# A change to a kernel

A Trainium2 kernel in raw Bass. Each change is traced through the code before it is run; then its result is given, and at the end why.

## The inputs

From the reference program:

~~~python
D_MODEL = 1024
BATCH = 1
SEQ = 256
DEPTH = 2
GRID_W = 64
CTX_LEN = 256
N_MIXERS = 3
N_HEADS = 16
N_KV_HEADS = 4
HEAD_DIM = D_MODEL // N_HEADS
Q_PER_KV = N_HEADS // N_KV_HEADS
QKV_DIM = (N_HEADS + 2 * N_KV_HEADS) * HEAD_DIM
ATTN_SCALE = HEAD_DIM ** -0.5
ROPE_THETA = 10000.0
BLOCK_Q = 128
WINDOW = 128
NA_WIN_H = 8
NA_WIN_W = 16
N_GROUPS = 4
EXPERTS_PER_GROUP = 8
N_EXPERTS = N_GROUPS * EXPERTS_PER_GROUP
TOP_K_IN_GROUP = 2
EXPERT_HIDDEN = D_MODEL // 2
MOE_BLOCK = 128
NORM_EPS = 1e-6
NEG_INF = -1e30
N_A_LAYERS = (DEPTH + N_MIXERS - 1) // N_MIXERS
N_B_LAYERS = (DEPTH + N_MIXERS - 2) // N_MIXERS
N_C_LAYERS = DEPTH // N_MIXERS
CHUNK = 64
BRANCH_W = 512
N_BRANCH = 3
EPS = 1e-6
SG_BLOCK = 128
SG_GROUPS = 4
SG_GROUP_W = BRANCH_W // SG_GROUPS
MLA_HEADS = 8
MLA_NOPE = 64
MLA_ROPE = 32
MLA_QK = MLA_NOPE + MLA_ROPE
MLA_V = 64
MLA_Q_RANK = 256
MLA_KV_RANK = 128
Q_BLOCK = 128
GLA_HEADS = 4
GLA_DK = 64
GLA_DV = 128
GLA_GATE_RANK = 16
GLA_TAU = 16.0
def setup_inputs(seed=0):
    out = dict(first_inputs(seed))
    for name, value in second_inputs(seed + 1).items():
        if name != "x":
            out[name + "_2"] = value
    return out
def setup_inputs(seed=0):
    import zlib
    import numpy as np
    out = dict(_drawn_inputs(seed))
    spreads = {}
    factors = {'g_attn': 5.827,
     'sink_a': 8.0,
     'gq_b': 8.0,
     'gk_b': 8.0,
     'b_group': 7.531,
     'b_router': 4.623,
     'sg_ln_g_2': 8.0,
     'sg_ln_b_2': 8.0,
     'sg_b_2': 8.0,
     'mla_cq_g_2': 8.0,
     'mla_ckv_g_2': 8.0,
     'mla_q_g_2': 8.0,
     'mla_k_g_2': 8.0,
     'gla_b_gate_2': 2.77,
     'gla_o_g_2': 6.323}
    for name, (base, spread) in spreads.items():
        noise = np.random.default_rng([zlib.crc32(name.encode()), seed]).standard_normal(out[name].shape)
        drawn = base * np.exp(spread * noise) if base else spread * noise
        out[name] = __import__('jax').numpy.asarray(drawn.astype(out[name].dtype))
    for name, factor in factors.items():
        out[name] = (out[name] * factor).astype(out[name].dtype)
    return out
~~~

## The kernel

This version passes the check below. Parts that the changes do not touch are left out, as marked.

~~~python
from contextlib import ExitStack
import concourse.bass as bass
from concourse import mybir
F32 = mybir.dt.float32
I32 = mybir.dt.int32
BF16 = mybir.dt.bfloat16
ALU = mybir.AluOpType
ACT = mybir.ActivationFunctionType
AX = mybir.AxisListType.X
P = 128
D = 1024
KD = D // P
NT = 4
LAT = 2
# ... lines 15 to 19 left out
EPS = 1e-6
# ... lines 21 to 32 left out
MH, MN, MR, MV = 8, 64, 32, 64
# ... lines 34 to 46 left out
C_GATE = C_ZC + GH * GV
BRANCHES = 3
# ... lines 49 to 67 left out
    def due(sem, n=1):
        taken[sem.name] = (taken[sem.name] if sem.name in taken else 0) + n
        return taken[sem.name]
    def one(sem):
        given[sem.name] = so_far(sem) + 1
        return 1
    def so_far(sem):
        return given[sem.name] if sem.name in given else 0
    return due, one, so_far
def build(nc, t, out):
    ctx = ExitStack()
    with ctx:
# ... lines 80 to 90 left out
        big = sb("big", [P, ACTV])
# ... lines 92 to 100 left out
        def cut(a, n, *dims, parts=P):
            v = big[0:parts, a:a + n]
            if len(dims) == 2:
                return v.rearrange("p (a b) -> p a b", a=dims[0])
            if len(dims) == 3:
                return v.rearrange("p (a b c) -> p a b c", a=dims[0], b=dims[1])
            return v
        def X(tile):
            return xl[:, tile, :] if tile < LAT else xc[:, tile - LAT, :]
# ... lines 110 to 150 left out
        R0 = 6144
# ... lines 152 to 174 left out
        HT2 = cut(0, 2048, KD, LAT * P)
        PROJ = cut(2048, 2 * C_GATE, LAT, C_GATE)
        R0 = 2048 + 2 * C_GATE
        LNG, LNB, CQG, CKVG = rt(BW), rt(BW), rt(QR), rt(KVR)
# ... lines 179 to 184 stand in the diff
        WUQ, WUKV = rt(2 * MH * MQK, 2, MH * MQK), rt(MH * (MN + MV))
        KVR_ = rt(2 * MH * (MN + MV), LAT, MH * (MN + MV))
        QK, SQ = rt(2 * MH * MQK, 2 * MH, MQK), rt(2 * MH * MQK, 2 * MH, MQK)
        assert R0 <= ACTV
# ... lines 189 to 194 left out
        R0 = WORK
# ... lines 196 to 201 left out
        assert R0 <= ACTV
        YT = [rt(4 * LAT * P, 4, LAT * P) for _ in range(2)]
        assert R0 <= ACTV
        R0 = WORK + BRANCHES * D
# ... lines 206 to 209 left out
        after = (LAT + 1) * BRANCHES * D
        T1 = spare[:, after:after + 2048].rearrange("p (k n) -> p k n", k=4)
        S12 = cut(2048 + 2 * C_GATE, 1024, 2, 512)
        S34 = spare[:, after + 2048:after + 3072].rearrange("p (s n) -> p s n", s=2)
# ... lines 214 to 219 stand in the diff
        def col(n):
            nonlocal s0
            s0 += n
            return small[:, s0 - n:s0]
        ss, rstd = col(8), col(8)
# ... lines 225 to 236 left out
        MT = [[col(16).rearrange("p (k s) -> p k s", k=KD) for _ in range(2)] for _ in range(2)]
        gT = col(40).rearrange("p (l k) -> p l k", l=5)
        gain = col(16).rearrange("p (l k) -> p l k", l=2)
        rtot, rden = col(2), col(2)
        eps2 = col(1)
# ... lines 242 to 245 left out
        BANK_F = (banks[2], banks[7], banks[6])
        w_in = [sem(f"weights_slot{i}") for i in range(SLOTS + 2)]
        s_unitA, s_unitD = sem("unit_for_scalar"), sem("unit_for_vector")
        s_outA, s_outD = sem("unit_taken_by_scalar"), sem("unit_taken_by_vector")
# ... lines 250 to 252 left out
        s_sum, s_root = sem("mean_squares_ready"), sem("roots_ready")
# ... lines 254 to 264 left out
        s_ss = sem("norm_sum")
# ... lines 266 to 299 left out
        s_v = sem("vector_chain")
        s_a = sem("scalar_chain")
        s_p2 = sem("second_vectors_loaded")
        s_rtot = sem("inverse_root_of_rows")
        s_bg = sem("gate_bias_loaded")
        s_fin, s_finA, s_finD = sem("beside_unit_ready"), sem("beside_unit_taken_by_scalar"), sem("beside_unit_taken_by_vector")
        s_mix, s_paired, s_gate = sem("mixed_weights_ready"), sem("paired_rows_scaled"), sem("gate_rows_ready")
        s_sig, s_sgd, s_mask = sem("gates_opened"), sem("spatial_rows_gated"), sem("mask_rows_loaded")
        s_dp, s_da = sem("vector_result_for_tensor"), sem("vector_result_for_scalar")
        s_ad = sem("scalar_result_for_vector")
# ... lines 310 to 325 left out
        for layer in range(2):
# ... lines 327 to 339 left out
            moe_at.append(len(stream))
# ... lines 341 to 345 left out
        LAST_IN = (C_GATE - 6 * 512) // 2
        IN_CHUNKS = [(c * 512, 512) for c in range(6)] + [(6 * 512 + i * LAST_IN, LAST_IN) for i in range(2)]
        IN_ORDER = (0, 1, 3, 2, 4, 5, 6, 7)
        HALF = KD // 2
# ... lines 350 to 362 stand in the diff
        STEPS = [(m, k) for m in range(len(BESIDE)) for k in range(BESIDE[m][3])]
        ENDS = [sum(b[3] for b in BESIDE[:m + 1]) for m in range(len(BESIDE))]
        BY_SCALAR = [b[0] in ("unit", "a11b11") for b in BESIDE]
        SCALAR_PER = sum(BY_SCALAR)
        VECTOR_PER = len(BESIDE) - SCALAR_PER
        F_BANK, F_BEHIND = [], []
        for m in range(2 * len(BESIDE)):
# ... lines 370 to 376 stand in the diff
            elif g == IN_PAIRS and name == "s1t1":
                F_BANK.append(2)
            else:
                F_BANK.append(F_BANK[into[0]] if into else 1 - F_BANK[-1] if m else 0)
            held = [i for i in range(m) if F_BANK[i] == F_BANK[m]]
            F_BEHIND.append(held[-1] if held else None)
        def beside_taken(n):
            layer, m = n // len(BESIDE), n % len(BESIDE)
            if BY_SCALAR[m]:
                return s_finA, layer * SCALAR_PER + sum(BY_SCALAR[:m + 1])
            return s_finD, layer * VECTOR_PER + m + 1 - sum(BY_SCALAR[:m + 1])
        def beside_index(layer, name, g):
            return layer * len(BESIDE) + [b[0:2] for b in BESIDE].index((name, g))
        def ended(a, b):
# ... lines 391 to 398 stand in the diff
                    kind, c = PAIRED[g][1 if name == "s3t3" else 0]
                    RELEASED.append((kind, layer, c))
        for layer in range(2):
            for c, n in [IN_CHUNKS[i] for i in IN_ORDER]:
# ... lines 403 to 455 left out
        def fill_items():
            items = [(q, k) for q in (1, 2, 3) for k in range(KD)]
# ... lines 458 to 466 left out
        marks = {}
        def quarters(layer, g):
            x, y, cols = PAIRED[g]
            vx, vy = (slot_view(slot_of[at[kind, layer, c]])[:, 0:KD * cols].rearrange("p (k n) -> p k n", k=KD)
                      for kind, c in (x, y))
            return vx[:, 0:4, :], vy[:, 0:4, :], vx[:, 4:8, :], vy[:, 4:8, :], cols
        def pair_rows(g):
            cols = PAIRED[g][2]
            if PAIRED[g][0][0] == "in":
                a = PAIRED[g][0][1]
                return [[PROJ[:, tile, a + c * cols:a + (c + 1) * cols] for c in range(2)] for tile in range(LAT)]
            a = PAIRED[g][0][1] * 512
# ... lines 479 to 485 stand in the diff
        def _(pe):
            due, one, so_far = counters()
            count = {"A": 0, "D": 0}
            o_units = [0]
            rings = {"A": (BANK_A, s_unitA, s_outA), "D": (BANK_D, s_unitD, s_outD)}
            def unit(which):
                bk, _, out_s = rings[which]
                n = count[which]
                count[which] += 1
                if n >= len(bk):
                    pe.wait_ge(out_s, n - len(bk) + 1)
                return bk[n % len(bk)] if "second" not in marks or which == "D" else bank_a(n)
            def taken(which):
                if count[which]:
                    pe.wait_ge(rings[which][2], count[which])
# ... lines 501 to 519 left out
            nc.tensor.transpose(unit("A")[:, 0:7 * KD], CROWS, ident[0:7 * KD, 0:7 * KD]).then_inc(s_unitA, 1)
# ... lines 521 to 879 left out
                    ins = nc.tensor.matmul(banks[6][:, 128:128 + 32 * n], C("before"), MS[:, a:b, :].rearrange("p t e -> p (t e)"),
                                           start=False, stop=True, skip_group_check=True)
# ... lines 882 to 917 left out
            def beside(layer, steps):
                for _ in range(steps):
                    m, k = STEPS[made[0] % len(STEPS)]
                    n = layer * len(BESIDE) + m
                    made[0] += 1
                    name, g, tile, ks = BESIDE[m]
                    u = BANK_F[F_BANK[n]]
                    if k == 0 and F_BEHIND[n] is not None:
                        pe.wait_ge(*beside_taken(F_BEHIND[n]))
                    if name == "unit":
                        c, cols = IN_CHUNKS[g]
                        w, at_ = weights(("in", layer, c))
                        ins = nc.tensor.matmul(u[:, 0:cols], HT2[:, k, tile * P:(tile + 1) * P],
                                               w[:, 0:KD * cols].rearrange("p (k n) -> p k n", k=KD)[:, k, :],
                                               start=(k == 0), stop=(k == ks - 1))
                        last_use[at_] = (s_fin, n + 1)
                    else:
                        x, y = (at[kind, layer, c] for kind, c in PAIRED[g][0:2])
                        b11, b12, b21, b22, cols = quarters(layer, g)
                        if k == 0 and name in ("a11b11", "a12b21"):
                            pe.wait_ge(w_in[slot_of[x]], 16 * arrival[x])
                        if k == 0 and name == "s4b22":
# ... lines 940 to 954 stand in the diff
                            last_use[y] = (s_fin, beside_index(layer, "s3t3", g) + 1)
                    if k == ks - 1:
                        ins.then_inc(s_fin, 1)
            def in_unit(layer, i, tile):
                c0, n = IN_CHUNKS[i]
                w, at_ = weights(("in", layer, c0))
                w = w[:, 0:KD * n].rearrange("p (k n) -> p k n", k=KD)
                u = unit("A")
                for k in range(KD):
                    ins = nc.tensor.matmul(u[:, 0:n], HT2[:, k, tile * P:(tile + 1) * P], w[:, k, :],
                                           start=(k == 0), stop=(k == KD - 1))
                ins.then_inc(s_unitA, 1)
                release(at_, "A")
                marks["in", layer, i, tile] = count["A"]
            def spatial(tile):
                pe.wait_ge(s_dp, due(s_dp))
# ... lines 971 to 975 left out
            def latents_turn(tile):
                pe.wait_ge(s_dp, due(s_dp))
# ... lines 978 to 990 left out
            def heads_turn():
                pe.wait_ge(s_dp, due(s_dp))
# ... lines 993 to 1006 left out
            def branch(layer, n, turned_at):
                pe.wait_ge(s_outA, turned_at)
# ... lines 1009 to 1021 left out
            rows_at = {}
            def rows_turn(layer, tile):
                pe.wait_ge(s_xr, 3 * NT + LAT + (tile + 1 if layer == 0 else 2 * LAT + tile + 1))
                turn_rows(X(tile), "AD")
                rows_at[tile] = count["A"], count["D"]
            def rows_turned(tile):
                pe.wait_ge(s_outA, rows_at[tile][0])
                pe.wait_ge(s_outD, rows_at[tile][1])
            last_block(1, (0,))
            last_block(1, (1,), (0,))
            rows_turn(0, 0)
# ... lines 1033 to 1045 stand in the diff
                    ins = nc.tensor.transpose(u[:, g * P:(g + 1) * P], SGW[:, g, :], ident)
                ins.then_inc(s_unitD, 1)
                for tile in range(LAT):
                    in_unit(layer, 3, tile)
                spatial(0)
                in_unit(layer, 2, 0)
                spatial(1)
                turned_at = latents_turn(0)
                in_unit(layer, 2, 1)
                pe.wait_ge(s_outA, turned_at)
# ... lines 1056 to 1059 left out
                pe.wait_ge(s_outA, turned_at)
# ... lines 1061 to 1065 left out
                for tile in range(LAT):
                    units = {}
                    n = P * (tile + 1)
                    for s in range(MH + 2):
# ... lines 1070 to 1073 left out
                        if 1 <= s <= MH:
                            h = s - 1
                            pe.wait_ge(s_outA, units[h])
# ... lines 1077 to 1095 left out
                            beside(layer, POINTS["heads"][tile])
# ... lines 1097 to 1176 left out
        def _(act):
            due, one, so_far = counters()
            count = {"A": 0}
# ... lines 1180 to 1197 left out
            def modulated_to_ht(layer, tiles):
                shift, scale = MT[layer]
                for tile in tiles:
                    u = take()
                    for k in range(4):
                        s = tile // LAT
                        ins = nc.scalar.activation(HT[:, k, tile * P:(tile + 1) * P], u[:, k * P:(k + 1) * P], ACT.Identity,
                                                   scale=scale[:, k, s:s + 1], bias=shift[:, k, s:s + 1])
# ... lines 1206 to 1211 left out
            for layer in range(2):
# ... lines 1213 to 1247 left out
                def probabilities(u):
# ... lines 1249 to 1253 left out
                    for r in range(2):
                        pr = PR[u % 3][:, r, :]
                        for i in range(2 if hh is None else 1):
                            n = 256 if hh is None else 512
                            h = 4 * g + 2 * (i if hh is None else hh) + r
                            ins = nc.scalar.activation(pr[:, i * n:(i + 1) * n], sc[r][:, i * n:(i + 1) * n], ACT.Exp,
                                                       bias=nm[:, h:h + 1], accum_out=rs[:, h:h + 1])
# ... lines 1261 to 1339 left out
            def ht2_out(tile, scale=None):
# ... lines 1341 to 1346 left out
                ins.then_inc(s_outA, 1)
            def sum_and_root(tile):
                act.wait_ge(s_xr, due(s_xr))
                nc.scalar.activation(junk[:, :], X(tile), ACT.Square, accum_out=ss[:, tile:tile + 1]).then_inc(s_a, one(s_a))
                act.wait_ge(s_a, so_far(s_a))
                nc.scalar.activation(rden[:, tile:tile + 1], ss[:, tile:tile + 1], ACT.Sqrt, scale=1.0 / D, bias=eps).then_inc(s_ss, 1)
            def weighted_sum(tile):
                act.wait_ge(s_xr, due(s_xr))
                nc.scalar.activation(junk[:, :], KVR_[:, tile, :], ACT.Square, accum_out=ss[:, 2 + tile:3 + tile]).then_inc(s_a, one(s_a))
                act.wait_ge(s_a, so_far(s_a))
                act.sem_inc(s_ss, 1)
            steps = [0]
            def beside(layer, n):
                first, steps[0] = steps[0], steps[0] + n
                for i in ended(first, steps[0]):
                    name, g, tile, _ = BESIDE[i % len(BESIDE)]
                    if name == "unit":
                        c, cols = IN_CHUNKS[g]
                        act.wait_ge(s_fin, i + 1)
                        nc.scalar.activation(PROJ[:, tile, c:c + cols], BANK_F[F_BANK[i]][:, 0:cols], ACT.Copy,
                                             scale=rtot[:, tile:tile + 1]).then_inc(s_finA, 1)
                    if name == "a11b11":
                        cols = PAIRED[g][2]
                        act.wait_ge(s_fin, i + 1)
                        nc.scalar.activation(ZS[:, 0, :] if g == IN_PAIRS else pair_rows(g)[1][0], BANK_F[F_BANK[i]][:, 0:cols], ACT.Copy).then_inc(s_finA, 1)
                    if name == "a12b21" and g == 1:
                        act.wait_ge(*beside_taken(beside_index(layer, "a22t4", 0)))
                        for tile in range(LAT):
                            v = PROJ[:, tile, IN_CHUNKS[6][0]:C_GATE]
                            nc.scalar.activation(v, v, ACT.Copy, scale=rtot[:, tile:tile + 1]).then_inc(s_paired, 1)
            def in_out(i, tile):
                c0, n = IN_CHUNKS[i]
                u = take()
                copy_out(PROJ[:, tile, c0:c0 + n], u[:, 0:n], rtot[:, tile:tile + 1])
# ... lines 1381 to 1390 left out
                    v = GS[tile][:, n * D:(n + 1) * D]
                    nc.scalar.activation(v, v, ACT.Sigmoid).then_inc(s_sig, 1)
            def branch_out(n):
                for tile in range(LAT):
# ... lines 1395 to 1418 stand in the diff
                in_out(3, 1)
                roots(hrs[:, 0:2])
                in_out(2, 0)
                roots(hrs[:, 0:2])
                latents_out(0)
                in_out(2, 1)
                act.wait_ge(s_outA, count["A"])
# ... lines 1426 to 1428 left out
                beside(layer, POINTS["rows"][0])
                roots(hrs[:, 0:2 * MH])
                beside(layer, POINTS["rows"][1])
                act.wait_ge(*beside_taken(beside_index(layer, "unit", 4) + 1))
                silu_rows(C_ZB)
                for tile in range(LAT):
                    n = P * (tile + 1)
                    for h in range(MH):
                        u = take()
                        act.wait_ge(s_max, due(s_max))
                        nc.scalar.activation(PR2[:, h % 2, 0:n], u[:, 0:n], ACT.Exp, bias=nm[:, h:h + 1], scale=MQK ** -0.5,
                                             accum_out=rs[:, h:h + 1]).then_inc(s_outA, 1)
                        beside(layer, POINTS["heads"][tile])
                act.wait_ge(s_paired, LAT * (layer + 1))
                silu_rows(C_ZC)
                for tile in range(LAT):
# ... lines 1445 to 1448 left out
                    nc.scalar.activation(LX[:, 0:256], LX[:, 0:256], ACT.Exp, scale=-1.0).then_inc(s_a, one(s_a))
                    act.wait_ge(s_a, so_far(s_a))
                    nc.scalar.activation(LX[:, 0:256], LX[:, 0:256], ACT.Ln, bias=1.0).then_inc(s_ad, 1)
# ... lines 1452 to 1456 left out
                    nc.scalar.activation(dec[0:GK, :], dec[0:GK, :], ACT.Exp).then_inc(s_ad, 1)
# ... lines 1458 to 1461 left out
                    beside(layer, POINTS["states"][tile])
# ... lines 1463 to 1468 left out
                open_gates(layer, 2)
                branch_out(2)
                for tile in range(LAT):
                    ht2_out(tile)
# ... lines 1473 to 1480 stand in the diff
            V = nc.vector
            count = {"D": 0}
            def take():
                count["D"] += 1
                dve.wait_ge(s_unitD, count["D"])
                return BANK_D[(count["D"] - 1) % len(BANK_D)]
            mark_at = [0]
            def mark():
                mark_at[0] = (mark_at[0] + 1) % 8
                return marks_col[:, mark_at[0]:mark_at[0] + 1]
            def note(sem):
                dve.wait_ge(s_outD, so_far(s_outD))
                V.memset(mark(), 0.0).then_inc(sem, one(sem))
            def bc(v, *shape):
                return v.to_broadcast(list(shape))
            def inverse_root(dst):
                dve.wait_ge(s_root, due(s_root))
                V.reciprocal(dst, dst).then_inc(s_v, one(s_v))
                dve.wait_ge(s_v, so_far(s_v))
            def ada_columns(layer):
                shift, scale = MT[layer]
# ... lines 1502 to 1508 left out
            def filled(q):
                dve.wait_ge(s_adak, marks["ada", q])
# ... lines 1511 to 1513 left out
                V.memset(mark(), 0.0).then_inc(s_ada, one(s_ada))
# ... lines 1515 to 1521 left out
            def x_there(tiles, s_there):
                dve.wait_ge(s_there, 16)
                for tile in tiles:
                    V.memset(ss[:, tile:tile + 1], 0.0).then_inc(s_xr, one(s_xr))
# ... lines 1526 to 1534 left out
            def normalized(tile):
                dve.wait_ge(s_ss, due(s_ss))
                V.reciprocal(rstd[:, tile:tile + 1], ss[:, tile:tile + 1]).then_inc(s_v, one(s_v))
# ... lines 1538 to 1540 left out
            def modulated_half(layer, tile):
                shift, scale = MT[layer]
# ... lines 1543 to 1896 left out
                    V.tensor_copy(mask16[:, 0, :], C("before"))
# ... lines 1898 to 2038 left out
            def ht2_out(tile, scale=None):
# ... lines 2040 to 2043 left out
                else:
                    V.tensor_tensor(dst, src, bc(scale[:, 4:8].unsqueeze(2), P, 4, P), ALU.mult).then_inc(s_outD, one(s_outD))
            def weighted(tile):
                V.tensor_tensor(KVR_[:, tile, :], X(tile), GF, ALU.mult).then_inc(s_xr, one(s_xr))
                dve.wait_ge(s_xr, so_far(s_xr))
            def inverse(dst, src):
                dve.wait_ge(s_ss, due(s_ss))
                V.reciprocal(dst, src).then_inc(s_v, one(s_v))
                dve.wait_ge(s_v, so_far(s_v))
            V.tensor_tensor(gain[:, 0, :], gT[:, 2, :], gT[:, 3, :], ALU.mult)
            V.tensor_copy(gain[:, 1, :], gT[:, 4, :]).then_inc(s_v, one(s_v))
# ... lines 2055 to 2072 stand in the diff
                V.tensor_reduce(dst, SQF[:, 1024:1024 + n], AX, ALU.add).then_inc(s_v, one(s_v))
                dve.wait_ge(s_v, so_far(s_v))
            steps = [0]
            def beside(layer, n):
                first, steps[0] = steps[0], steps[0] + n
                for i in ended(first, steps[0]):
                    name, g, _, _ = BESIDE[i % len(BESIDE)]
                    if name in ("unit", "a11b11"):
                        continue
                    if g == IN_PAIRS:
                        dve.wait_ge(s_fin, i + 1)
                        out_rows(layer, name, BANK_F[F_BANK[i]])
# ... lines 2085 to 2090 stand in the diff
                        dve.wait_ge(*beside_taken(beside_index(layer, "a11b11", g)))
                        V.tensor_tensor(z11, u, z21, ALU.add).then_inc(s_finD, 1)
                        mixed_weights(layer, g, 2)
                    if name == "s1t1":
                        V.tensor_tensor(z22, u, z21, ALU.add).then_inc(s_finD, 1)
                        mixed_weights(layer, g, 3)
                    if name == "s2t2":
                        V.tensor_tensor(z12, u, z21, ALU.add).then_inc(s_finD, 1)
                        mixed_weights(layer, g, 4)
                    if name == "s4b22":
                        dve.wait_ge(*beside_taken(beside_index(layer, "s2t2", g)))
                        V.tensor_tensor(z12, u, z12, ALU.add).then_inc(s_finD, 1)
                        gate_rows(layer, g - 1, 0)
                    if name == "s3t3":
                        V.tensor_tensor(z22, u, z22, ALU.add).then_inc(s_finD, 1)
                        gate_rows(layer, g - 1, 1)
                    if name == "a22t4":
                        V.tensor_tensor(z21, u, z21, ALU.add).then_inc(s_finD, 1)
                        mixed_weights(layer, g + 1, 1)
                        if g + 1 == IN_PAIRS:
                            for tile in range(LAT):
                                gate_rows(layer, g, tile)
            def out_rows(layer, name, u):
# ... lines 2114 to 2117 left out
                if name == "s2t2":
                    dve.wait_ge(*beside_taken(beside_index(layer, "a11b11", IN_PAIRS)))
                    V.tensor_tensor(ZS[:, 1, :], u, ZS[:, 0, :], ALU.add).then_inc(s_finD, 1)
                if name == "s1t1":
                    V.tensor_tensor(ZS[:, 2, :], u, ZS[:, 0, :], ALU.add).then_inc(s_finD, 1)
                    dve.wait_ge(*beside_taken(beside_index(layer, "s1t1", IN_PAIRS)))
                    done(V.tensor_tensor(x0, x0, ZS[:, 0:2, :], ALU.add))
                if name == "a12b21":
                    V.tensor_tensor(x0[:, 0, :], u, x0[:, 0, :], ALU.add).then_inc(s_finD, 1)
                    done(V.tensor_tensor(x1, x1, ZS[:, 0:3:2, :], ALU.add))
                if name == "s4b22":
                    V.tensor_tensor(x0[:, 1, :], u, x0[:, 1, :], ALU.add).then_inc(s_finD, 1)
                    V.memset(mark(), 0.0).then_inc(s_xr, one(s_xr))
                if name == "s3t3":
                    V.tensor_tensor(x1[:, 1, :], u, x1[:, 1, :], ALU.add)
                    V.tensor_tensor(x1[:, 0, :], u, x1[:, 0, :], ALU.add).then_inc(s_finD, 1)
                    dve.wait_ge(*beside_taken(beside_index(layer, "s3t3", IN_PAIRS)))
                if name == "a22t4":
                    V.tensor_tensor(x1[:, 0, :], u, x1[:, 0, :], ALU.add).then_inc(s_finD, 1)
                    dve.wait_ge(*beside_taken(beside_index(layer, "a22t4", IN_PAIRS)))
                    V.memset(mark(), 0.0).then_inc(s_xr, one(s_xr))
            def out_weights(layer, which):
                b11, b12, b21, b22, cols = quarters(layer, IN_PAIRS)
                if which == 1:
                    dve.wait_ge(s_unitA, marks["branched", layer])
# ... lines 2143 to 2145 left out
                else:
                    dve.wait_ge(s_mix, so_far(s_mix))
                dst, a, b = ((T1, b12, b11), (T2, b22, T1), (T3, b22, b12), (T4, b21, T2))[which - 1]
                V.tensor_tensor(dst, a, b, ALU.subtract).then_inc(s_mix, one(s_mix))
            def merged_rows(layer):
                dve.wait_ge(s_outA, marks["merged_turned", layer])
                V.tensor_tensor(S1, A21, A22, ALU.add).then_inc(s_v, one(s_v))
                dve.wait_ge(s_v, so_far(s_v))
                V.tensor_tensor(S2, S1, A11, ALU.subtract).then_inc(s_dp, one(s_dp))
                V.tensor_tensor(S3, A11, A21, ALU.subtract)
                dve.wait_ge(s_dp, so_far(s_dp))
                V.tensor_tensor(S4, A12, S2, ALU.subtract).then_inc(s_dp, one(s_dp))
            def gate_rows(layer, g, tile):
                if g < 1:
                    return
                dve.wait_ge(*beside_taken(beside_index(layer, "a22t4", g)))
                v = GS[tile][:, (g - 1) * D:g * D]
                V.scalar_tensor_tensor(v, v, rtot[:, tile:tile + 1], BG[:, (g - 1) * D:g * D], ALU.mult, ALU.add).then_inc(s_gate, 1)
            def mixed_weights(layer, g, which):
                if g == IN_PAIRS:
                    return
                b11, b12, b21, b22, cols = quarters(layer, g)
                t1 = T1[:, :, 0:cols]
                if which == 1:
                    for kind, c in PAIRED[g][0:2]:
                        n = at[kind, layer, c]
                        dve.wait_ge(w_in[slot_of[n]], 16 * arrival[n])
                    V.tensor_tensor(t1, b12, b11, ALU.subtract).then_inc(s_mix, one(s_mix))
                dve.wait_ge(s_mix, so_far(s_mix))
                if which == 2:
                    V.tensor_tensor(b11, b22, t1, ALU.subtract).then_inc(s_mix, one(s_mix))
                if which == 3:
                    V.tensor_tensor(b12, b22, b12, ALU.subtract).then_inc(s_mix, one(s_mix))
# ... lines 2179 to 2197 stand in the diff
                V.tensor_copy(SGT, u[:, :].rearrange("p (g n) -> p g n", g=SG_GROUPS)).then_inc(s_v, one(s_v))
                dve.wait_ge(s_v, so_far(s_v))
                V.memset(SGT[64:P, :, 0:64], 0.0).then_inc(s_outD, one(s_outD))
                dve.wait_ge(s_outD, so_far(s_outD))
                for tile in range(LAT):
                    dve.wait_ge(s_ad, due(s_ad))
# ... lines 2204 to 2208 left out
                    V.tensor_scalar(v, v, hss[:, 0:1], None, ALU.subtract).then_inc(s_v, one(s_v))
                    dve.wait_ge(s_v, so_far(s_v))
                    square_sum(hss[:, 1:2], v, BW)
                    V.tensor_scalar(hrs[:, 0:1], hss[:, 1:2], 1.0 / BW, EPS, ALU.mult, ALU.add).then_inc(s_sum, one(s_sum))
# ... lines 2213 to 2215 left out
                    V.tensor_tensor(v, v, LNB, ALU.add).then_inc(s_dp, one(s_dp))
                    dve.wait_ge(s_dp, so_far(s_dp))
                for tile in range(LAT):
                    dve.wait_ge(s_outA, marks["in", layer, 3, tile])
# ... lines 2220 to 2222 left out
                    V.tensor_scalar(hrs[:, 0:1], hss[:, 0:1], 1.0 / QR, EPS, ALU.mult, ALU.add).then_inc(s_v, one(s_v))
                    dve.wait_ge(s_v, so_far(s_v))
                    V.tensor_scalar(hrs[:, 1:2], hss[:, 1:2], 1.0 / KVR, EPS, ALU.mult, ALU.add).then_inc(s_sum, one(s_sum))
# ... lines 2226 to 2228 left out
                    V.scalar_tensor_tensor(ckv, ckv, hrs[:, 1:2], CKVG, ALU.mult, ALU.mult).then_inc(s_dp, one(s_dp))
                    dve.wait_ge(s_dp, so_far(s_dp))
# ... lines 2231 to 2237 left out
                for tile in range(LAT):
# ... lines 2239 to 2242 left out
                    for c in range(2):
                        u = take()
                        V.tensor_copy(KVR_[:, tile, c * 512:(c + 1) * 512], u[:, :]).then_inc(s_outD, one(s_outD))
# ... lines 2246 to 2252 left out
                    V.tensor_copy(QK[:, MH:2 * MH, 0:MN],
                                       KVR_[:, tile, :].rearrange("p (h d) -> p h d", h=MH)[:, :, 0:MN]).then_inc(s_v, one(s_v))
# ... lines 2255 to 2304 left out
                            beside(layer, POINTS["heads"][tile])
# ... lines 2306 to 2321 left out
                for tile in range(LAT):
# ... lines 2323 to 2372 left out
                    V.memset(mark(), 0.0).then_inc(s_dp, one(s_dp))
# ... lines 2374 to 2383 left out
                    V.tensor_scalar(hrs[:, 0:GH], hss[:, 0:GH], 1.0 / GV, EPS, ALU.mult, ALU.add).then_inc(s_sum, one(s_sum))
# ... lines 2385 to 2392 left out
                V.memset(mark(), 0.0).then_inc(s_dp, one(s_dp))
# ... lines 2394 to 2410 left out
                V.memset(mark(), 0.0).then_inc(s_dp, one(s_dp))
# ... lines 2412 to 2414 left out
                merged_rows(layer)
                out_weights(layer, 3)
                out_weights(layer, 4)
                beside(layer, 6 * HALF)
# ... lines 2419 to 2428 stand in the diff
            G = nc.gpsimd
            def load_vector(dst, row, s, n=16):
                pool.dma_start(dst, row.partition_broadcast(dst.shape[0])).then_inc(s, n)
            def mod(layer, s, which):
# ... lines 2433 to 2697 left out
~~~

## The check

Each version is built for the chip and then run in the instruction-level simulator with its race detector on. The run must end, and the outputs must be finite and agree with the reference within bounds. A version can fail by a data race, a semaphore race, a deadlock, NaN or inf, wrong values, a read of memory that it has not written, or a refusal by the build. The simulator fills memory that was never written with NaN and refuses most reads of bytes that still belong to an earlier tile. The race detector takes semaphore waits and drains, with what follows from them, as order. Queue order serves between TensorE's matmuls and transposes, except in the row-tile case below; on another engine it does not order a compute instruction's write after an earlier compute instruction's read, whatever the distance. It also counts as data races, when nothing orders them, two engines on one PSUM bank and 32-partition quadrant, reads included; two matmuls from different row tiles of one tiling mode into one bank and quadrant; and two Pool instructions in which different Q7 cores both read or both write the same 16 partitions, the cores being counted from each operand's start partition. A wait on an engine's compute instruction covers its earlier compute instructions. Most reads of SBUF or PSUM bytes last written under another tensor's name are refused, padding included.

## Change 1, to the kernel above

~~~diff
--- before.py
+++ after.py
@@ -179,6 +179,7 @@
         GMLA, OG = rt(2 * MQK, 2, MQK), rt(GV)
         WGU, BGU, SGB = rt(256)[0:GR], rt(256)[0:1], rt(4)
         CT = rt(3 * P, 3, P)
+        PR2T2 = cut(R0, 1024, 2, 512)
         PR2, PT2 = rt(512, 2, 256), rt(512, 2, 256)
         TMP = PR2.rearrange("p a b -> p (a b)")
         WORK = R0
@@ -214,6 +215,8 @@
         S1, S2, S3, S4 = (v.rearrange("p (k n) -> p k n", k=4) for v in (S12[:, 0, :], S12[:, 1, :], S34[:, 0, :], S34[:, 1, :]))
         T2, T3, T4 = (cut(2048 + 2048 * i, 2048, 4, 512) for i in range(3))
         ZS = cut(WORK, 3 * 512, 3, 512)
+        F12 = PR2T2
+        SF1, SF2 = (F12[:, i, :].rearrange("p (k n) -> p k n", k=4) for i in range(2))
         A11, A12 = HT2[:, 0:4, 0:P], HT2[:, 4:8, 0:P]
         A21, A22 = HT2[:, 0:4, P:2 * P], HT2[:, 4:8, P:2 * P]
         s0 = 0
@@ -350,13 +353,16 @@
         PAIRED = [(("in", IN_CHUNKS[6][0]), ("in", IN_CHUNKS[7][0]), LAST_IN)]
         PAIRED += [(("gate", 2 * n), ("gate", 2 * n + 1), 512) for n in range(BRANCHES)]
         IN_PAIRS = len(PAIRED)
-        BESIDE = [("unit", i, tile, KD) for i in (4, 5) for tile in range(LAT)] + [("a11b11", 0, None, HALF)]
+        FIRST = IN_PAIRS + 1
+        BESIDE = [(name, FIRST, None, HALF) for name in ("a11b11", "a12b21", "s1t1", "s2t2", "s4b22", "s3t3", "a22t4")]
+        BESIDE += [("unit", i, tile, KD) for i in (4, 5) for tile in range(LAT)] + [("a11b11", 0, None, HALF)]
         for g in range(len(PAIRED)):
             BESIDE += [(name, g, None, HALF) for name in ("a12b21", "s1t1", "s2t2", "s4b22", "s3t3")]
             if g + 1 < IN_PAIRS:
                 BESIDE.append(("a11b11", g + 1, None, HALF))
             BESIDE.append(("a22t4", g, None, HALF))
         PAIRED.append((("out2", 0), ("out2", 1), 512))
+        PAIRED.append((("in", IN_CHUNKS[0][0]), ("in", IN_CHUNKS[1][0]), 512))
         BESIDE += [(name, IN_PAIRS, None, HALF) for name in ("a11b11", "s2t2", "s1t1", "a12b21", "s4b22", "s3t3", "a22t4")]
         ADDS_TO = {"s4b22": "s1t1", "s3t3": "s2t2", "a22t4": "s3t3"}
         T_NUMBER = {"s1t1": 1, "s2t2": 2, "s3t3": 3, "a22t4": 4}
@@ -370,7 +376,9 @@
             name, g = BESIDE[m % len(BESIDE)][0:2]
             into = [i for i in range(m) if name in ADDS_TO and i // len(BESIDE) == m // len(BESIDE)
                     and BESIDE[i % len(BESIDE)][0:2] == (ADDS_TO[name], g)]
-            if g == IN_PAIRS and name == "a22t4":
+            if g == FIRST and name in ("a12b21", "s1t1", "s2t2", "a22t4"):
+                F_BANK.append(2 if name == "s1t1" else 1 - F_BANK[m - 1] if name == "a12b21" else F_BANK[m - (3 if name == "s2t2" else 5)])
+            elif g == IN_PAIRS and name == "a22t4":
                 F_BANK.append(F_BANK[m - 3])
             elif g == IN_PAIRS and name == "a12b21":
                 F_BANK.append(F_BANK[m - 3])
@@ -391,8 +399,9 @@
             return [layer * len(BESIDE) + m for layer in range(2) for m in range(len(BESIDE)) if a < layer * len(STEPS) + ENDS[m] <= b]
         RELEASED = []
         for layer in range(2):
-            RELEASED += [("in", layer, IN_CHUNKS[i][0]) for i in IN_ORDER[:6]]
             for name, g, _, _ in BESIDE:
+                if name == "unit" and ("in", layer, IN_CHUNKS[3][0]) not in RELEASED:
+                    RELEASED += [("in", layer, IN_CHUNKS[i][0]) for i in (3, 2, 4, 5)]
                 if name == "a11b11" and g == IN_PAIRS:
                     RELEASED += [("branch", layer, b) for b in range(BRANCHES)]
                 if name in ("s3t3", "a22t4"):
@@ -479,7 +488,7 @@
             return [[GS[tile][:, a + c * 512:a + (c + 1) * 512] for c in range(2)] for tile in range(LAT)]
         POINTS = {"rows": (18, 20), "heads": (4, 3), "decay": (3, 6), "logs": (7, 7), "exps": (7, 6),
                   "turned": (3, 3), "states": (4, 4)}
-        assert sum(sum(v) * (MH if name == "heads" else 1) for name, v in POINTS.items()) == ENDS[-8]
+        assert sum(sum(v) * (MH if name == "heads" else 1) for name, v in POINTS.items()) == len(STEPS) - 2 * 7 * HALF
         def bank_a(n):
             return BANK_A[n % 3] if n < marks["second"] else BANK_A[(n - marks["second"]) % 2]
         @block.tensor
@@ -940,15 +949,18 @@
                             pe.wait_ge(w_in[slot_of[y]], 16 * arrival[y])
                         if k == 0 and g == IN_PAIRS and name in ("s2t2", "s4b22"):
                             pe.wait_ge(s_dp, due(s_dp))
+                        if k == 0 and g == FIRST and name == "s1t1":
+                            pe.wait_ge(s_dp, due(s_dp))
                         if k == 0 and name in T_NUMBER:
-                            pe.wait_ge(s_mix, 4 * (len(PAIRED) * layer + g) + T_NUMBER[name])
+                            pe.wait_ge(s_mix, 4 * (len(PAIRED) * layer + (g + 1) % len(PAIRED)) + T_NUMBER[name])
                         if g == IN_PAIRS:
                             t2, t3, t4 = T2, T3, T4
                         else:
                             t2, t3, t4 = b11, b12, b21
-                        a, b = {"a11b11": (A11, b11), "a12b21": (A12, b21), "s1t1": (S1, T1[:, :, 0:cols]), "s2t2": (S2, t2),
+                        s1, s2 = (SF1, SF2) if g == FIRST else (S1, S2)
+                        a, b = {"a11b11": (A11, b11), "a12b21": (A12, b21), "s1t1": (s1, T1[:, :, 0:cols]), "s2t2": (s2, t2),
                                 "s4b22": (S4, b22), "s3t3": (S3, t3), "a22t4": (A22, t4)}[name]
-                        ins = nc.tensor.matmul(u[:, 0:cols], a[:, k, :], b[:, k, :], start=(k == 0 and (name not in ADDS_TO or (g == IN_PAIRS and name == "a22t4"))),
+                        ins = nc.tensor.matmul(u[:, 0:cols], a[:, k, :], b[:, k, :], start=(k == 0 and (name not in ADDS_TO or (g in (IN_PAIRS, FIRST) and name == "a22t4"))),
                                                stop=(k == ks - 1), skip_group_check=True)
                         last_use[x] = last_use[y] = (s_fin, n + 1)
                         if name == "a22t4":
@@ -1033,13 +1045,12 @@
             last_block(1, (1,), (1,))
             for layer in range(2):
                 rows_turned(0)
-                in_unit(layer, 0, 0)
+                beside(layer, HALF)
                 rows_turn(layer, 1)
-                in_unit(layer, 1, 0)
+                marks["rows_turned", layer] = rows_at[1]
+                beside(layer, HALF)
                 rows_turned(1)
-                marks["rows_turned", layer] = rows_at[1]
-                in_unit(layer, 0, 1)
-                in_unit(layer, 1, 1)
+                beside(layer, 5 * HALF)
                 pe.wait_ge(s_dp, due(s_dp))
                 u = unit("D")
                 for g in range(SG_GROUPS):
@@ -1395,24 +1406,24 @@
                     u = take()
                     copy_out(YT[n % 2][:, :, tile * P:(tile + 1) * P], u[:, :].rearrange("p (k n) -> p k n", k=4))
             ht2_out(0, gain[:, 0, :])
-            for tile in range(LAT):
-                sum_and_root(tile)
-            for tile in range(LAT):
-                weighted_sum(tile)
-            act.wait_ge(s_sum, due(s_sum))
-            nc.scalar.activation(rtot, rtot, ACT.Sqrt, scale=1.0 / D, bias=eps2).then_inc(s_root, 1)
             for layer in range(2):
-                act.wait_ge(s_rtot, LAT * layer + 1)
-                in_out(0, 0)
                 ht2_out(1, gain[:, layer, :])
+                beside(layer, 7 * HALF)
+                if layer == 0:
+                    for tile in range(LAT):
+                        sum_and_root(tile)
+                    for tile in range(LAT):
+                        weighted_sum(tile)
+                    act.wait_ge(s_sum, due(s_sum))
+                    nc.scalar.activation(rtot, rtot, ACT.Sqrt, scale=1.0 / D, bias=eps2).then_inc(s_root, 1)
+                else:
+                    for tile in range(LAT):
+                        sum_and_root(tile)
                 act.wait_ge(s_rtot, LAT * layer + LAT)
-                in_out(1, 0)
-                in_out(0, 1)
-                in_out(1, 1)
-                act.wait_ge(s_outA, count["A"])
+                act.wait_ge(*beside_taken(beside_index(layer, "a22t4", FIRST)))
                 for tile in range(LAT):
                     v = PROJ[:, tile, C_U:C_U + 2 * BW]
-                    nc.scalar.activation(v, v, ACT.Gelu_apprx_tanh).then_inc(s_ad, 1)
+                    nc.scalar.activation(v, v, ACT.Gelu_apprx_tanh, scale=rtot[:, tile:tile + 1]).then_inc(s_ad, 1)
                 roots(hrs[:, 0:1])
                 in_out(3, 0)
                 roots(hrs[:, 0:1])
@@ -1473,8 +1484,6 @@
                 beside(layer, 7 * HALF)
                 if layer == 0:
                     ht2_out(0, gain[:, 1, :])
-                    for tile in range(LAT):
-                        sum_and_root(tile)
         @block.vector
         def _(dve):
             due, one, so_far = counters()
@@ -2055,18 +2064,6 @@
             dve.wait_ge(s_v, so_far(s_v))
             combine(0)
             combine(1, lambda: ht2_out(0, gain[:, 0, :]))
-            weighted(0)
-            weighted(1)
-            for tile in range(LAT):
-                inverse(rstd[:, tile:tile + 1], rden[:, tile:tile + 1])
-            for tile in range(LAT):
-                dve.wait_ge(s_ss, due(s_ss))
-            V.scalar_tensor_tensor(rtot, ss[:, 0:LAT], EPS, ss[:, LAT:2 * LAT], ALU.mult, ALU.add).then_inc(s_sum, one(s_sum))
-            dve.wait_ge(s_root, due(s_root))
-            V.reciprocal(rtot, rtot).then_inc(s_rtot, one(s_rtot))
-            dve.wait_ge(s_rtot, so_far(s_rtot))
-            V.memset(mark(), 0.0).then_inc(s_rtot, one(s_rtot))
-            V.tensor_scalar(X(0), KVR_[:, 0, :], rstd[:, 0:1], None, ALU.mult).then_inc(s_v, one(s_v))
             def square_sum(dst, v, n):
                 V.tensor_tensor(SQF[:, 1024:1024 + n], v, v, ALU.mult).then_inc(s_v, one(s_v))
                 dve.wait_ge(s_v, so_far(s_v))
@@ -2085,6 +2082,19 @@
                         continue
                     cols = PAIRED[g][2]
                     (z11, z12), (z21, z22) = pair_rows(g)
+                    if g == FIRST and name in ("s4b22", "s3t3", "a22t4"):
+                        u = BANK_F[F_BANK[i]]
+                        dve.wait_ge(s_fin, i + 1)
+                        dve.wait_ge(*beside_taken(i - 2))
+                        if name == "s4b22":
+                            V.tensor_tensor(z12, u, z12, ALU.add).then_inc(s_finD, 1)
+                        if name == "s3t3":
+                            V.tensor_tensor(z22, u, z22, ALU.add)
+                            V.tensor_tensor(z21, u, z21, ALU.add).then_inc(s_finD, 1)
+                        if name == "a22t4":
+                            dve.wait_ge(*beside_taken(i - 1))
+                            V.tensor_tensor(z21, u, z21, ALU.add).then_inc(s_finD, 1)
+                        continue
                     u = BANK_F[F_BANK[i]][:, 0:cols]
                     dve.wait_ge(s_fin, i + 1)
                     if name == "a12b21":
@@ -2179,19 +2189,47 @@
                 if which == 4:
                     V.tensor_tensor(b21, b21, b11, ALU.subtract).then_inc(s_mix, one(s_mix))
             def mixed_rows(layer):
+                V.tensor_tensor(S1, A21, A22, ALU.add).then_inc(s_v, one(s_v))
+                dve.wait_ge(s_v, so_far(s_v))
+                V.tensor_tensor(S2, S1, A11, ALU.subtract).then_inc(s_v, one(s_v))
+            def first_rows(layer):
+                dve.wait_ge(s_outD, so_far(s_outD))
                 dve.wait_ge(s_outA, marks["rows_turned", layer][0])
-                V.tensor_tensor(S1, A21, A22, ALU.add).then_inc(s_v, one(s_v))
-                dve.wait_ge(s_v, so_far(s_v))
-                V.tensor_tensor(S2, S1, A11, ALU.subtract).then_inc(s_v, one(s_v))
+                V.tensor_tensor(SF1, A21, A22, ALU.add).then_inc(s_v, one(s_v))
+                dve.wait_ge(s_v, so_far(s_v))
+                V.tensor_tensor(SF2, SF1, A11, ALU.subtract).then_inc(s_dp, one(s_dp))
                 V.tensor_tensor(S3, A11, A21, ALU.subtract)
-                dve.wait_ge(s_v, so_far(s_v))
-                V.tensor_tensor(S4, A12, S2, ALU.subtract).then_inc(s_v, one(s_v))
+                dve.wait_ge(s_dp, so_far(s_dp))
+                V.tensor_tensor(S4, A12, SF2, ALU.subtract).then_inc(s_v, one(s_v))
             for layer in range(2):
+                mixed_weights(layer, FIRST, 1)
                 ht2_out(1, gain[:, layer, :])
+                first_rows(layer)
+                beside(layer, 2 * HALF)
                 if layer == 0:
-                    dve.wait_ge(s_outD, so_far(s_outD))
-                    V.tensor_scalar(X(1), KVR_[:, 1, :], rstd[:, 1:2], None, ALU.mult).then_inc(s_v, one(s_v))
-                    dve.wait_ge(s_v, so_far(s_v))
+                    weighted(0)
+                beside(layer, HALF)
+                if layer == 0:
+                    weighted(1)
+                    for tile in range(LAT):
+                        inverse(rstd[:, tile:tile + 1], rden[:, tile:tile + 1])
+                beside(layer, 2 * HALF)
+                if layer == 0:
+                    for tile in range(LAT):
+                        dve.wait_ge(s_ss, due(s_ss))
+                    V.scalar_tensor_tensor(rtot, ss[:, 0:LAT], EPS, ss[:, LAT:2 * LAT], ALU.mult, ALU.add).then_inc(s_sum, one(s_sum))
+                    for tile in range(LAT):
+                        V.tensor_scalar(X(tile), KVR_[:, tile, :], rstd[:, tile:tile + 1], None, ALU.mult).then_inc(s_v, one(s_v))
+                    dve.wait_ge(s_root, due(s_root))
+                    V.reciprocal(rtot, rtot).then_inc(s_rtot, one(s_rtot))
+                    dve.wait_ge(s_rtot, so_far(s_rtot))
+                    V.memset(mark(), 0.0).then_inc(s_rtot, one(s_rtot))
+                    dve.wait_ge(s_v, so_far(s_v))
+                else:
+                    for tile in range(LAT):
+                        inverse(rtot[:, tile:tile + 1], rden[:, tile:tile + 1])
+                        V.memset(mark(), 0.0).then_inc(s_rtot, one(s_rtot))
+                beside(layer, 2 * HALF)
                 dve.wait_ge(s_p2, due(s_p2, 16 * N_P2))
                 V.memset(mark(), 0.0).then_inc(s_dp, one(s_dp))
                 u = take()
@@ -2419,10 +2457,6 @@
                 if layer == 0:
                     ht2_out(0, gain[:, 1, :])
                 beside(layer, HALF)
-                if layer == 0:
-                    for tile in range(LAT):
-                        inverse(rtot[:, tile:tile + 1], rden[:, tile:tile + 1])
-                        V.memset(mark(), 0.0).then_inc(s_rtot, one(s_rtot))
         @block.gpsimd
         def _(pool):
             due, one, so_far = counters()
~~~

### Trace

1. The diff, hunk by hunk:
 - `PR2T2 = cut(R0, 1024, 2, 512)` views the bytes of `PR2`, `PT2`; `SF1`, `SF2` view it.
 - `FIRST` puts seven Winograd products of input chunks 0 and 1 at the head of `BESIDE`; `PAIRED` gains a sixth entry.
 - `F_BANK` gains rules for FIRST; `RELEASED` is re-ordered; the `POINTS` assert changes.
 - PE: an `s_dp` wait for FIRST `s1t1`, new `s_mix` targets, `s1, s2`, and a start flag for `a22t4`.
 - PE layer start: four `in_unit` calls become `beside` of 1, 1 and 5 HALF.
 - ACT: root work moves behind `beside(layer, 7 * HALF)`; Gelu takes `scale=rtot`.
 - DVE: the prologue moves into the layer; FIRST gets its own branches for `s4b22`, `s3t3`, `a22t4`; `first_rows` is split from `mixed_rows`; the layer 1 `rtot` inverse moves.

2. Indices. `IN_PAIRS` = 4 and FIRST = 5. `PAIRED[4]` is out2 and `PAIRED[5]` is the chunk pair at columns 0 and 512, appended in that order. `pair_rows(5)` gives `z11 z12` on tile 0 and `z21 z22` on tile 1, 512 columns each. The assert subtracts 14*HALF, meaning the seven FIRST and seven out2 products. Those FIRST products are issued as 1+1+5 on PE, 7 on ACT, and 2+1+2+2 on DVE. The counts agree.

3. Banks, layer 0. m=0 `a11b11` gets 0, m=1 `a12b21` gets 1, m=2 `s1t1` gets 2, m=3 `s2t2` gets F_BANK[0]=0, m=4 `s4b22` joins `s1t1` in 2, m=5 `s3t3` joins `s2t2` in 0, and m=6 `a22t4` gets F_BANK[1]=1. The next unit takes 0. In layer 1 the entry bank is 1 minus the out2 bank, which is 0 or 1, so still valid. `F_BEHIND` is None, None, None, 0, 2, 3, 1. Earlier users of banks[2], banks[7] and banks[6] in the expert phase stand in left-out lines, so their ordering is not decided here.

4. Does FIRST accumulate rightly? `s4b22` and `s3t3` start False over their partners' groups; `a22t4` starts True alone in its bank. The Trainium skill's PSUM page says a first matmul clears the bank's bits and later ones add; it also allows a synchronised read in mid-group. No foreign group opens in these banks between them.

5. Algebra. ACT puts P1 in `z21`. Then z11 = P2+P1, z22 = P5+P1, z12 = P6+P1. `s4b22` adds P5+P3 to z12. `s3t3` adds P6+P7 to z22 and to z21. `a22t4` adds P4 to z21. These are the four correct blocks. The Gelu then scales the raw projection by `rtot`, which is what `in_out` did before.

6. `s_mix`. DVE does FIRST before all other pairs, so its targets are 4*(6*layer + 0)+T. `(5+1) % 6` is 0, pair 0 maps to 1, and out2 (4) maps to 5. Layer 0 FIRST waits 1, 2, 3, 4 and layer 1 waits 25 to 28. Agreement.

7. Operands of PE. `s1t1` waits `s_dp`, incremented by the SF2 write, which itself waited for SF1. Are S3 and S4 ready for `s3t3` and `s4b22`? PE `s4b22` waits for m=2 taken. DVE takes m=2 after `first_rows`, and that wait covers S3 and S4. Closed. `rows_turned(1)` stands before the remaining five products, so A21 and A22 are complete.

8. In-place weights. b11 is rewritten after `s_fin` of `a12b21`, which covers `a11b11` on PE. b21 is rewritten after `s_fin` of `s2t2`. Nothing overlaps.

9. Norm semaphores. ACT runs two `sum_and_root`, then two `weighted_sum`; DVE runs `weighted(0)`, `weighted(1)`, two inverses, two `s_ss` waits, then `s_sum`, and ACT answers with `s_root`. ACT needs only `s_fin` 1 before that, so no cycle shows. `s_rtot` reaches 2 in layer 0 and 4 in layer 1, and ACT waits for 2 and 4. X is rewritten after both sums were awaited.

10. DVE branch for FIRST `s4b22`, i=4 in layer 0. The lines are `dve.wait_ge(s_fin, i + 1)`, `dve.wait_ge(*beside_taken(i - 2))`, then `V.tensor_tensor(z12, u, z12, ALU.add)`. Who wrote z12? `s2t2`, m=3: `V.tensor_tensor(z12, u, z21, ALU.add).then_inc(s_finD, 1)`. The counts are `beside_taken(2)` = `s_finD` 3-1 = 2 and `beside_taken(3)` = 4-1 = 3. The wait is for 2, which the `s1t1` take satisfies; the z12 write is the third increment.

11. Could another wait cover the third increment? After `s2t2`, `mixed_weights(layer, g, 4)` waits `s_mix` at 3, an increment made before the z12 write, then writes b21 and raises `s_mix` to 4, which DVE has not awaited by then. `s_fin` >= 5 comes from PE `s4b22`, whose own waits are m=2 taken (`F_BEHIND`=2) and a weight load; `s4b22` is not in `T_NUMBER`. PE waits for m=3 only at `s3t3`, which is later. Both calls lie in the same `beside(layer, 2 * HALF)`, so no code stands between them. The generic branch names `s2t2` in its wait at this same place.

12. Does queue order serve instead? The Trainium skill's VectorE page says that the pipeline drain does not make a same-engine read-after-write safe and that a semaphore is the ordering. It also says one intervening op removed the stale read in measurement, and the b21 subtract intervenes. Values would therefore likely be right, yet a detector working from waits sees the z12 write and its read as unordered. Layer 1 repeats it.

13. Neighbours. i=5 waits m=3, which covers z22 from m=2 and the old readers of z21. i=6 waits i-1=5, which covers z21 from `s3t3`. Only i=4 is short by one.

14. Weighing. The arithmetic, banks, weights and counters close. The z12 access lacks its wait on every schedule, in the first layer. The unseen bank and `T1` history in the expert phase could add only more races. The forecast is a data race on `PROJ` tile 0, columns 512 to 1023, between two VectorE instructions.

Verdict before the run: it fails with a data race (chance of passing: 14 in 100).

### Result

The version failed with a data race.

~~~text
RaceCondition: Single-core race (core 0)
READ(big) without proper synchronization with prior op WRITE(big) which is DVE instruction #1341, but this READ is only synchronized with DVE instructions through #1340.
Prior Instruction I-11205 : DVE TensorTensor wait:S[beside_unit_ready]>=4 out=[dt.float32@big_set+2560:[[22016, 128], [1, 512]]] in=[dt.float32@bank_set+1024:[[4096, 128], [1, 512]], dt.float32@big_set+6064:[[22016, 128], [1, 512]]] op=AluOpType.add  update:S[beside_unit_taken_by_vector]++1
Current Instruction I-11210 : DVE TensorTensor wait:S[beside_unit_taken_by_vector]>=2 out=[dt.float32@big_set+2560:[[22016, 128], [1, 512]]] in=[dt.float32@bank_set+3072:[[4096, 128], [1, 512]], dt.float32@big_set+2560:[[22016, 128], [1, 512]]] op=AluOpType.add  update:S[beside_unit_taken_by_vector]++1
~~~

## Trying a fix

Steps 10 to 13 of the trace found this: I-11205 is FIRST `s2t2`, writing z12 as DVE #1341, and I-11210 is `s4b22`, whose wait for 2 reaches only #1340. The wait must name `s2t2`, whose `s_finD` count is 3.

~~~diff
--- before.py
+++ after.py
@@ -2086,5 +2086,5 @@
                         u = BANK_F[F_BANK[i]]
                         dve.wait_ge(s_fin, i + 1)
-                        dve.wait_ge(*beside_taken(i - 2))
+                        dve.wait_ge(*beside_taken(beside_index(layer, "s2t2", FIRST)))
                         if name == "s4b22":
                             V.tensor_tensor(z12, u, z12, ALU.add).then_inc(s_finD, 1)
~~~

Waiting for `s2t2` orders the z12 write before `s4b22` reads it, in both layers. For `s3t3` the count is unchanged; `a22t4` keeps its stronger wait on `i - 1`. The awaited increment precedes the wait in the vector queue, so no deadlock or extra count arises. The main risk is a hidden later fault, in the layer 1 norm order or in left-out users of the shared buffers. Passing is more likely than not. Chance of passing: 76 in 100.

The patched version passed the check.

The run confirms that a wait on `s2t2` closes the race and that nothing later in either layer fails the check; it was not run on a chip. The patch cures the fault without surplus order and gives up no part of the change. One sentence before the patch needs a correction: the wait for 2 itself reaches only the `s1t1` take. The order through #1340 comes from other waits, such as those of `inverse` on `s_v`, which in layer 0 stand between that take and the `s2t2` write.

## Why change 1 failed

The rule, from the check and the message, is that a read after a write on the same VectorE queue needs a wait or a drain that reaches the writer, directly or by what follows from it. Before the change `in_out` on ScalarE wrote these columns, with no VectorE sum; the generic `s4b22` branch names `s2t2` in its wait.

On a chip the Trainium skill's VectorE page calls unsynchronised same-engine reads stale, but measured one intervening Vector op as removing that. The b21 subtract stands between, so likely only the checker objects.

The trace in hindsight. Steps 10 and 11 decided it, and both hold: the awaited count is one short, and neither `s_mix` nor `s_fin` covers the write. Step 4's claim that no foreign group opens between the partners is borne out by printed lines: entries 2 to 6 are issued by the single call `beside(layer, 5 * HALF)`. Step 3 left the earlier bank users open; the patched version's pass settles that for the checker, since the patch changes only one wait. Step 9 leaves out waits where it says that ACT needs only `s_fin` 1: `sum_and_root` and `weighted_sum` also wait for `s_xr`. The pass shows that no deadlock came of it. Step 12's remark that values would likely be right was not tested.

To carry over. When a new accumulation order gets its own branch with a relative wait such as `beside_taken(i - 2)`, resolve it to a semaphore value for each name and compare it with the increment of the last writer of every operand read, same-engine writers included. Where it falls short, look for another wait or a drain that covers the writer.
